# A change to a kernel

A Trainium2 kernel in raw Bass for eight cores. Each change is traced through the code before it is run; then its result is given, and at the end why.

## The inputs

From the reference program:

~~~python
D_MODEL = 1024
BATCH = 1
SEQ = 1024
DEPTH = 1
CTX_LEN = 256
GRID_W = 64
POOL_WIDTH = D_MODEL
POOL_GROUPS = 4
POOL_GROUP_DIM = POOL_WIDTH // POOL_GROUPS
POOL_WINDOWS = (2, 4, 8, 16)
N_HEADS = 16
QK_NOPE = 128
QK_ROPE = 64
V_DIM = 128
Q_LORA = 256
KV_LORA = 128
MLA_WIDTH = N_HEADS * V_DIM
ROPE_THETA = 10000.0
Q_BLOCK = 128
NORM_EPS = 1e-6
IN_SPLITS = (POOL_WIDTH, POOL_WIDTH, Q_LORA, KV_LORA + QK_ROPE, MLA_WIDTH, D_MODEL, D_MODEL)
IN_WIDTH = sum(IN_SPLITS)
kernel_name = "hybrid_pool_mla_prefix_dit_block"
_drawn_inputs = setup_inputs
def setup_inputs(seed: int = 0) -> dict:
    key = jax.random.key(seed)
    ks = jax.random.split(key, 20)
    f32 = jnp.float32
    n = lambda k, shape, s: jax.random.normal(k, shape, f32) * s
    return {
        "x": n(ks[0], (BATCH, SEQ, D_MODEL), 1.0),
        "c": n(ks[1], (BATCH, D_MODEL), 1.0),
        "ctx": n(ks[2], (BATCH, CTX_LEN, D_MODEL), 1.0),
        "c_ctx": n(ks[3], (D_MODEL,), 1.0),
        "ada_w": n(ks[4], (DEPTH, D_MODEL, 3 * D_MODEL), D_MODEL ** -0.5),
        "ada_b": n(ks[5], (DEPTH, 3 * D_MODEL), 0.02),
        "norm_g": 1.0 + n(ks[6], (DEPTH, D_MODEL), 0.05),
        "w_in": n(ks[7], (DEPTH, D_MODEL, IN_WIDTH), D_MODEL ** -0.5),
        "b_gate": n(ks[8], (DEPTH, 2 * D_MODEL), 0.02),
        "w_pool": n(ks[9], (DEPTH, POOL_GROUPS, POOL_GROUP_DIM, POOL_GROUP_DIM), POOL_GROUP_DIM ** -0.5),
        "pool_scale": 1.0 + n(ks[10], (DEPTH, POOL_WIDTH), 0.1),
        "q_norm_g": 1.0 + n(ks[11], (DEPTH, Q_LORA), 0.05),
        "w_qb": n(ks[12], (DEPTH, Q_LORA, N_HEADS * (QK_NOPE + QK_ROPE)), Q_LORA ** -0.5),
        "kv_norm_g": 1.0 + n(ks[13], (DEPTH, KV_LORA), 0.05),
        "w_kvb": n(ks[14], (DEPTH, KV_LORA, N_HEADS * (QK_NOPE + V_DIM)), KV_LORA ** -0.5),
        "w_proj_pool": n(ks[15], (DEPTH, POOL_WIDTH, D_MODEL), POOL_WIDTH ** -0.5),
        "w_proj_mla": n(ks[16], (DEPTH, MLA_WIDTH, D_MODEL), MLA_WIDTH ** -0.5),
        "w_out": n(ks[17], (DEPTH, D_MODEL, D_MODEL), D_MODEL ** -0.5),
        "final_g": 1.0 + n(ks[18], (D_MODEL,), 0.05),
    }
def setup_inputs(seed=0):
    import zlib
    import numpy as np
    out = dict(_drawn_inputs(seed))
    spreads = {}
    factors = {'ctx': 8.0,
     'ada_b': 4.093,
     'norm_g': 2.679,
     'b_gate': 8.0,
     'q_norm_g': 8.0,
     'kv_norm_g': 8.0}
    for name, (base, spread) in spreads.items():
        noise = np.random.default_rng([zlib.crc32(name.encode()), seed]).standard_normal(out[name].shape)
        drawn = base * np.exp(spread * noise) if base else spread * noise
        out[name] = __import__('jax').numpy.asarray(drawn.astype(out[name].dtype))
    for name, factor in factors.items():
        out[name] = (out[name] * factor).astype(out[name].dtype)
    return out
~~~

## The kernel

This version passes the check below. Parts that the changes do not touch are left out, as marked.

~~~python
from contextlib import ExitStack
import numpy as np
import concourse.bass as bass
from concourse import mybir
F32 = mybir.dt.float32
F32R = mybir.dt.float32r
BF16 = mybir.dt.bfloat16
ACT = mybir.ActivationFunctionType
ALU = mybir.AluOpType
AX_X = mybir.AxisListType.X
CORES = 8
P = 128
D = 1024
KT = D // P
SEQ = 1024
CTX = 256
XT = SEQ // P
CT = CTX // P
NKT = XT + CT
KEYS = NKT * P
BANK = 512
HEADS = 16
# ... lines 23 to 26 left out
ROPE = 64
RH = ROPE // 2
# ... lines 29 to 31 left out
KVL = 128
KVW = KVL + ROPE
WINDOWS = (2, 4, 8, 16)
GROUPS = len(WINDOWS)
GD = D // GROUPS
HALO = max(WINDOWS) // 2
LO_ROWS = 32
HALO_ROWS = 2 * LO_ROWS
QKT = KT // 4
# ... lines 41 to 50 left out
V_END = 43
PW = 2048
# ... lines 53 to 59 stand in the diff
STEP_UNITS = [[("gm", 0)], [("mix", 0), ("gp", 0)], [("gp", 1)], [("gm", 1)], [("pp", 0)], [("pp", 1)],
              [("mp", 0)], [("pm", 0), ("pm", 1)], [("gm", 2)], [("mp", 1)], [("gm", 3)], [("pm", 2)], [("pm", 3)],
# ... lines 62 to 64 left out
UNIT_PIECES = {"gm": 2, "gp": 2, "mp": 2, "mm": 2, "pp": 2, "pm": 1, "mix": 1, "wo": 4, "gate": 0}
RAW_KINDS = ("scale", "shift", "x", "qn", "qr", "kb", "mix", "gate")
# ... lines 67 to 73 stand in the diff
    pieces = list(FIRST_PIECES)
    for units in STEP_UNITS + [TAIL_UNITS]:
# ... lines 76 to 79 left out
    return pieces
PIECES = stream_order()
# ... lines 82 to 88 stand in the diff
def unit_pieces(unit):
    kind, n = unit
    return [(kind, n * UNIT_PIECES[kind] + j) for j in range(UNIT_PIECES[kind])]
def step_pieces(h):
    units = STEP_UNITS[h] if h < HEADS else TAIL_UNITS if h == HEADS else []
    pieces = [p for u in units for p in unit_pieces(u) if p in SPLIT_AT]
    if HALVED in units:
        del pieces[0]
# ... lines 97 to 103 stand in the diff
def lo_on_pool(p):
    return p in POOL_LOW
# ... lines 106 to 134 left out
W_USES = w_uses()
W_AT = {u: n for n, u in enumerate(W_USES)}
W_BANK = [(n + (n > W_AT["o", PAIRS - 1]) + (n > W_AT["pm", 6])) % 2 for n in range(len(W_USES))]
# ... lines 138 to 155 stand in the diff
ROW_AT = {r: n for n, r in enumerate(ROWS)}
# ... lines 157 to 165 left out
        self.engine, self.sem, self.n = engine, sem, 0
# ... lines 167 to 170 left out
def mm3(nc, out, ah, al, bh, bl, first, last):
    nc.tensor.matmul(out, ah, bh, start=first, stop=False)
    nc.tensor.matmul(out, ah, bl, start=False, stop=False)
    return nc.tensor.matmul(out, al, bh, start=False, stop=last)
def build_program(nc, k):
    with ExitStack() as ctx:
        def sb(name, shape, dt=F32, place=ctx):
            return place.enter_context(nc.sbuf_tensor(name, shape, dt))
        def sem(name):
            return ctx.enter_context(nc.semaphore(name))
        ident = sb("ident", [P, P])
        ones = sb("ones", [P, 1])
# ... lines 183 to 189 left out
        mod_shift = sb("mod_shift", [P, KT, 2])
        gain = sb("gain", [P, KT, 2])
        ssq = sb("ssq", [P, NKT + 1])
        rms = sb("rms", [P, NKT + 1])
        rstd = sb("rstd", [P, NKT + 1])
# ... lines 195 to 208 left out
        whi = sb("whi", [P, NH, PW], F32R)
# ... lines 210 to 220 stand in the diff
            xTH = sb("xTH", [P, XB, BANK], F32R, place)
# ... lines 222 to 230 left out
        ctokL = sb("ctokL", [P, NKT, KVL], F32R)
        with ExitStack() as place:
            wkv = sb("wkv", [P, KT, KVW], place=place)
            kv = sb("kv", [P, NKT, KVW], place=place)
            cn = sb("cn", [P, NKT, KVL], place=place)
            kr = sb("kr", [P, NKT, ROPE], place=place)
        qtH = sb("qtH", [P, HEADS, P], F32R)
        qtL = sb("qtL", [P, HEADS, P], F32R)
        q2T = sb("q2T", [P, HEADS, P], F32R)
        with ExitStack() as place:
            xr = sb("xr", [P, D], place=place)
            xh = sb("xh", [P, D], place=place)
        hTH = sb("hTH", [P, KT, P], F32R)
        hTL = sb("hTL", [P, KT, P], F32R)
        with ExitStack() as early:
            with ExitStack() as place:
                wx = sb("wx", [P, KT, 2, KVW], F32R, place)
# ... lines 248 to 250 left out
            with ExitStack() as place:
                q2 = sb("q2", [P, HEADS, 2, ROPE], F32R, place)
# ... lines 253 to 265 stand in the diff
            qnT = sb("qnT", [P, QLT, P], place=early)
            with ExitStack() as place:
# ... lines 268 to 299 left out
        psS = ctx.enter_context(nc.psum_tensor("psS", [P, 3 * BANK], F32))
        psT = [ctx.enter_context(nc.psum_tensor(f"psT{b}", [P, BANK], F32)) for b in range(2)]
        psO = ctx.enter_context(nc.psum_tensor("psO", [P, BANK], F32))
        psW = [ctx.enter_context(nc.psum_tensor(f"psW{b}", [P, BANK], F32)) for b in range(2)]
        const_in = sem("const_in")
        kv_in = sem("kv_in")
        halo_in = sem("halo_in")
        win_in = sem("win_in")
# ... lines 308 to 319 left out
        xh_zero = sem("xh_zero")
# ... lines 321 to 331 left out
        scale_rdy = sem("scale_rdy")
        shift_rdy = sem("shift_rdy")
        wg_rdy = sem("wg_rdy")
        wgH_rdy = sem("wgH_rdy")
        wgL_rdy = sem("wgL_rdy")
        ssq_rdy = sem("ssq_rdy")
        rms_rdy = sem("rms_rdy")
# ... lines 339 to 358 stand in the diff
        lsq_rdy = sem("lsq_rdy")
# ... lines 360 to 395 left out
        def lo(p):
            return wlo[:, AT[p] % NR, :]
        def hi(p):
            return whi[:, SPLIT_AT[p] % NH, :]
# ... lines 400 to 427 left out
        def x_tile(t):
            return raw(("x", t // 2))[:, (t % 2) * D:(t % 2 + 1) * D]
# ... lines 430 to 436 left out
        def t_freed(n):
            return n + 1 - sum(1 for u in T_USES[:n + 1] if u[0] == "qn")
        def s_bank(b):
            return psS[:, b * BANK:(b + 1) * BANK]
        def end_bank(i):
# ... lines 442 to 455 stand in the diff
            for c in range(0, PW, step):
                cols = slice(c, c + step)
                last = engine.tensor_tensor(lo(p)[:, cols], raw(p)[:, cols], hi(p)[:, cols].bitcast(F32), ALU.subtract)
# ... lines 459 to 462 left out
        def _(sp):
            def piece(p):
                i = AT[p]
                if i >= NR:
# ... lines 467 to 473 stand in the diff
                        sp.wait_ge(gate_used, 2 * (j + 1))
                    else:
                        wait_used(sp, old)
                source = k.xk[p[1]] if p[0] == "x" else k.stream[STREAM_AT[p]]
                sp.dma_start(raw(p), source).then_inc(raw_in[i % NR], 16)
            def row_of(r):
                n = ROW_AT[r]
                if n == 0:
                    sp.wait_ge(hTL_rdy, 1)
                if n >= 2:
# ... lines 484 to 496 stand in the diff
                if p == ("gm", 2):
                    sp.wait_ge(l_ps, L_END)
                    sp.dma_start(wv[:], k.wv).then_inc(wv_in, 16)
# ... lines 500 to 504 left out
                if p == ("gate", 3):
                    wait_used(sp, ("pp", 3))
# ... lines 507 to 511 left out
            for c, half_rdy in enumerate((out0_rdy, out1_rdy)):
                sp.wait_ge(half_rdy, 1)
                cc = slice(c * BANK, (c + 1) * BANK)
                sp.dma_start(k.out[:, cc], resg[:, cc]).then_inc(out_done, 16)
            sp.wait_ge(out_done, 32)
        @block.gpsimd
        def _(pool):
            def low(p):
                if p in SPLIT_AT and lo_on_pool(p):
                    low_part(nc.gpsimd, p, POOL_PARTS).then_inc(lo_pool, 1)
# ... lines 522 to 527 stand in the diff
                q = slice(j * QKT, (j + 1) * QKT)
                nc.gpsimd.tensor_tensor(wg[:, q, :], wkv[:, q, :], gain[:, q, 1:2].to_broadcast([P, QKT, KVW]),
                                        ALU.mult).then_inc(wg_rdy, 1)
                pool.wait_ge(wg_rdy, 5 + j)
                nc.gpsimd.tensor_copy(wc[:, q, 0, :], wg[:, q, :]).then_inc(wgH_rdy, 1)
# ... lines 533 to 542 stand in the diff
            for t in range(0, NKT, 2):
                last = nc.gpsimd.tensor_tensor(ctokL[:, t:t + 2, :], cn[:, t:t + 2, :],
                                               ctokH[:, t:t + 2, :].bitcast(F32), ALU.subtract)
            last.then_inc(ctokL_rdy, 1)
            half = HEADS // 2
            pool.wait_ge(q2H_rdy, 1)
            nc.gpsimd.tensor_tensor(q2[:, 0:half, 1, :], qr[:, 0:half, :], q2[:, 0:half, 0, :].bitcast(F32),
                                    ALU.subtract).then_inc(q2L_rdy, 1)
# ... lines 551 to 555 left out
        def _(act):
            settle = Settled(act, act_step)
            def copy(out, x, scale=1.0):
                return nc.scalar.activation(out, x, ACT.Copy, scale=scale)
            def high(p):
# ... lines 561 to 564 left out
                copy(hi(p), raw(p)).then_inc(hi_rdy, 1)
            def ada_rows(m):
                act.wait_ge(rows_ps, m + 1)
                j = m % 4
                if m == 4:
                    act.wait_ge(ada_ps, 4)
                copy(ada_row[:, j * GD:(j + 1) * GD], s_bank(j % 2 if m < 4 else 2)[:, 0:GD]).then_inc(rows_rdy, 1)
            def turned_x(n):
                act.wait_ge(t_ps, n + 1)
# ... lines 574 to 590 stand in the diff
                copy(cTH[:, t0 * P:t1 * P], s_bank(u % 3)[:, 0:(t1 - t0) * P]).then_inc(l_act, 1)
            act.wait_ge(vt_in, 16)
            nc.scalar.activation(th_c[:].rearrange("p a j -> p j a"),
                                 vt[:, V_C:V_C + 2 * KT].rearrange("p (j a) -> p j a", j=2), ACT.Tanh, scale=0.5
# ... lines 595 to 608 stand in the diff
                    wait_raw(act, ("x", t // 2))
                    src = x_tile(t)
                else:
# ... lines 612 to 618 stand in the diff
                                     ).then_inc(ssq_rdy, 1)
            def root(t0, n, done):
                act.wait_ge(ssq_rdy, done)
# ... lines 622 to 632 stand in the diff
                turned_x(2 * t)
# ... lines 634 to 645 stand in the diff
            high(("u", 0))
            act.wait_ge(kvb_ps, 1)
            copy(kvrow[0:2, :], psO[0:2, 0:KVW]).then_inc(kvrow_rdy, 1)
            act.wait_ge(w_ps, W_AT["qa", 0] + 1)
# ... lines 650 to 656 stand in the diff
                copy(qnope[:, 4 * n:4 * n + 4, :], psT[T_AT["qn", n] % 2][:].rearrange("p (a n) -> p a n", n=P)
# ... lines 658 to 663 left out
            nc.scalar.activation(lrms[:], lss[:], ACT.Sqrt, scale=1.0 / KVL, bias=eps[:, 0:1]).then_inc(lrms_rdy, 1)
# ... lines 665 to 673 left out
            for u in range(L_KR, L_Q):
# ... lines 675 to 677 left out
                copy(k2L[:, t0 * P:(t0 + 2) * P], b[:, 2 * P:4 * P]).then_inc(l_act, 1)
            for n in range(HEADS // 4):
                if n == 1:
                    act.wait_ge(qr_rdy, 2)
                    copy(q2[:, :, 0, :], qr[:]).then_inc(q2H_rdy, 1)
                u = L_Q + n
                act.wait_ge(l_ps, u + 1)
# ... lines 685 to 691 stand in the diff
                    act.wait_ge(t_ps, T_PT + 3 * h)
                nc.scalar.activation(E[:], psS[:, 0:KEYS], ACT.Exp, bias=nmax[:, h:h + 1], accum_out=sums[:, h:h + 1]
# ... lines 694 to 729 left out
            for h in range(HEADS):
# ... lines 731 to 741 left out
                first = 0 if h == LATE_STEP else 2 if h == 1 else 1
# ... lines 743 to 780 left out
        def _(dve):
            settle = Settled(dve, dve_step)
            tt, stt, ts = nc.vector.tensor_tensor, nc.vector.scalar_tensor_tensor, nc.vector.tensor_scalar
            def sub_hi(out, x, h):
                return tt(out, x, h.bitcast(F32), ALU.subtract)
            def low(p):
                if p in SPLIT_AT and not lo_on_pool(p):
                    low_part(nc.vector, p).then_inc(lo_dve, 1)
# ... lines 789 to 802 left out
            def turned_x(n):
                dve.wait_ge(t_hi, n + 1)
                sub_hi(xTL[:, n % XB, :], psT[n % 2][:], xTH[:, n % XB, :]).then_inc(t_free, 1)
            def modulation(m):
                dve.wait_ge(ada_ps, m + 1)
                q = slice(m % 4 * QKT, (m % 4 + 1) * QKT)
                bias = (V_SC if m < 4 else V_SH) + m % 4 * QKT
                out = (mod_scale if m < 4 else mod_shift)[:, q, :]
                parts = turned_rows(m).rearrange("p (a j) -> p a j", j=2)
                step = stt(out=out, in0=parts, scalar=0.5,
                           in1=vt[:, bias:bias + QKT].unsqueeze(2).to_broadcast([P, QKT, 2]), op0=ALU.mult,
                           op1=ALU.add)
                if m >= 4:
                    step.then_inc(shift_rdy, 1)
                    return
                settle(step)
                ng = V_NG + m * QKT
                stt(out=gain[:, q, :], in0=out, scalar=1.0,
                    in1=vt[:, ng:ng + QKT].unsqueeze(2).to_broadcast([P, QKT, 2]), op0=ALU.add, op1=ALU.mult
                    ).then_inc(scale_rdy, 1)
                dve.wait_ge(scale_rdy, m + 1)
            def gained_weights(m):
                if m == 0:
                    dve.wait_ge(kv_in, 16)
                q = slice(m * QKT, (m + 1) * QKT)
                tt(wg[:, q, :], wkv[:, q, :], gain[:, q, 0:1].to_broadcast([P, QKT, KVW]), ALU.mult
                   ).then_inc(wg_rdy, 1)
            def gained_low(m):
# ... lines 831 to 882 stand in the diff
                turned_x(2 * t + 1)
                if t - 1 in SHIFT_AT:
# ... lines 885 to 907 stand in the diff
            dve.wait_ge(kvb_ps, 2)
            settle(nc.vector.tensor_copy(kvb[:].rearrange("p a n -> p (a n)"), s_bank(2)[:, 0:2 * KVW]))
            latents_of(NKT - 1)
            dve.wait_ge(w_ps, W_AT["qnT", 0] + 1)
# ... lines 912 to 918 stand in the diff
            def branch_in(g):
                dve.wait_ge(w_ps, W_AT["u", g] + 1)
                ts(pooled[:, g * GD:(g + 1) * GD], bank(("u", g))[:, 0:GD], cinv[:, g:g + 1], None, ALU.mult
                   ).then_inc(w_free, 1)
            dve.wait_ge(lsq_rdy, 1)
            nc.vector.tensor_reduce(lss[:], lsq[:], AX_X, ALU.add).then_inc(lss_rdy, 1)
# ... lines 925 to 930 left out
            first, second = kv[:, 0:XT, KVL:KVL + RH], kv[:, 0:XT, KVL + RH:KVW]
# ... lines 932 to 969 left out
            def query_rotary(n):
                dve.wait_ge(t_ps, T_AT["q2", n] + 1)
                nc.vector.tensor_copy(q2T[:, 4 * n:4 * n + 4, :],
                                      psT[T_AT["q2", n] % 2][:].rearrange("p (a n) -> p a n", n=P)).then_inc(t_free, 1)
            query_low(0)
            half = HEADS // 2
            dve.wait_ge(q2H_rdy, 1)
            sub_hi(q2[:, half:, 1, :], qr[:, half:, :], q2[:, half:, 0, :]).then_inc(q2L_rdy, 1)
# ... lines 978 to 980 left out
            query_rotary(1)
# ... lines 982 to 988 stand in the diff
                nc.vector.tensor_reduce(nmax[:, h:h + 1], psS[:, 0:KEYS], AX_X, ALU.max, negate=True
# ... lines 990 to 1135 left out
            ts(resg[:, 0:BANK], resg[:, 0:BANK], frms[:, 2:3], None, ALU.mult).then_inc(out0_rdy, 1)
        @block.tensor
        def _(pe):
            mm = nc.tensor.matmul
            def turn(out, x):
                return nc.tensor.transpose(out, x, ident[:])
            def w_bank(use):
                n = used_before(use)
                if n is not None:
# ... lines 1145 to 1152 stand in the diff
                        pe.wait_ge(t_free, t_freed(old))
                return psT[n % 2]
            def l_bank(u):
# ... lines 1156 to 1158 left out
                return s_bank(u % 3)
            def turn_rows(m):
# ... lines 1161 to 1167 stand in the diff
                    last = mm(turned_rows(m)[:, 2 * i:2 * (i + 1)], ada_row[:, o * P:(o + 1) * P], pick[:], start=True,
                              stop=True)
                last.then_inc(ada_ps, 1)
            def ada(m):
                p = ("scale" if m < 4 else "shift", m % 4)
                wait_raw(pe, p)
                if m == 0:
                    pe.wait_ge(cond32_rdy, 1)
                if m in (2, 3) or m > 4:
                    pe.wait_ge(rows_rdy, m - 1 if m < 4 else m)
                ps = s_bank(m % 2 if m < 4 else 2)
                for kt in range(KT):
                    q = slice(kt % QUADS * QUAD, (kt % QUADS + 1) * QUAD)
# ... lines 1181 to 1265 stand in the diff
            for kt in range(KT):
                last = mm(psO[0:2, 0:KVW], mod_shift[:, kt, :], wkv[:, kt, :], start=(kt == 0), stop=(kt == KT - 1))
# ... lines 1268 to 1270 left out
            pe.wait_ge(hTL_rdy, 1)
# ... lines 1272 to 1276 left out
            last.then_inc(w_ps, 1)
# ... lines 1278 to 1284 left out
            pe.wait_ge(w_free, W_AT["qa", 0] + 1)
# ... lines 1286 to 1297 stand in the diff
                    ps = l_bank(u)
# ... lines 1299 to 1302 left out
            pe.wait_ge(w_free, W_AT["qnT", 0] + 1)
# ... lines 1304 to 1346 left out
            for n in range(HEADS // 4):
                ps = t_bank(T_AT["q2", n])
                for i in range(4):
# ... lines 1350 to 1358 stand in the diff
                else:
                    pe.wait_ge(l_act, L_END)
                    pe.wait_ge(l_dve, l_dve_count(L_END - 1))
                    pe.wait_ge(t_free, t_freed(T_AT["q2", HEADS // 4 - 1]))
# ... lines 1363 to 1514 left out
def rope_tables():
    half = ROPE // 2
# ... lines 1517 to 1522 left out
def windows(core):
    own = np.arange(core * P, (core + 1) * P)
    halo = np.concatenate([own[0] - HALO + np.arange(HALO), own[-1] + 1 + np.arange(HALO)])
    win = np.zeros((P, 2, GROUPS, P), np.float32)
# ... lines 1527 to 1539 left out
def kernel(x, c, ctx, c_ctx, ada_w, ada_b, norm_g, w_in, b_gate, w_pool, pool_scale, q_norm_g, w_qb,
# ... lines 1541 to 1558 left out
            return feature_tiles(ada_w, 0, KT, {"shift": 0, "scale": D}[kind] + j * GD, GD)
# ... lines 1560 to 1594 left out
    for core in range(CORES):
        order = [(core + i) % XT for i in range(XT)]
        tiles = [x[t * P:(t + 1) * P] for t in order] + [ctx[t * P:(t + 1) * P] for t in range(CT)]
        xh = np.zeros((HALO_ROWS, D), np.float32)
# ... lines 1599 to 1605 left out
        win, cinv = windows(core)
# ... lines 1607 to 1618 left out
~~~

## The check

Each version is built for the chip and then run in the instruction-level simulator with its race detector on. The run must end, and the outputs must be finite and agree with the reference within bounds. A version can fail by a data race, a semaphore race, a deadlock, NaN or inf, wrong values, a read of memory that it has not written, or a refusal by the build. The simulator fills memory that was never written with NaN and refuses most reads of bytes that still belong to an earlier tile.

## Change 1, to the kernel above

~~~diff
--- before.py
+++ after.py
@@ -53,7 +53,8 @@
 NR = 5
 NH = 4
 WARM_UP = 14
-WARM_BETWEEN = (8, 8, 8, 12)
+WARM_TOKENS = (24, 20)
+WARM_SCALE = 8
 XB = 4
 QUADS, QUAD = 4, P // 4
 POOL_PARTS = 4
@@ -67,7 +68,7 @@
 GATE_AFTER = {("gm", 3): 0, ("pm", 2): 1, ("pm", 3): 2, ("mm", 0): 3}
 GATE_STEPS = (11, 12, 13, 14)
 LATE_STEP = 12
-FIRST_PIECES = [("scale", 0), ("scale", 1), ("scale", 2), ("scale", 3), ("x", 0), ("x", 1), ("shift", 0), ("x", 2),
+FIRST_PIECES = [("x", 0), ("scale", 0), ("scale", 1), ("scale", 2), ("scale", 3), ("x", 1), ("shift", 0), ("x", 2),
                 ("shift", 1), ("x", 3), ("shift", 2), ("x", 4), ("shift", 3), ("qa", 0), ("u", 0), ("qn", 0),
                 ("qn", 1), ("qr", 0), ("u", 1), ("kb", 0), ("u", 2), ("u", 3)]
 def stream_order():
@@ -82,7 +83,7 @@
 AT = {p: i for i, p in enumerate(PIECES)}
 SPLIT = [p for p in PIECES if p[0] not in RAW_KINDS]
 SPLIT_AT = {p: j for j, p in enumerate(SPLIT)}
-HIGH_AFTER = {9: [("qa", 0)]}
+HIGH_AFTER = {NKT - 1: [("qa", 0)]}
 HALVES = [p for p in PIECES if p[0] in ("gm", "gp", "mp", "mm", "pp", "wo") and p[1] % UNIT_PIECES[p[0]] < (
     2 if p[0] == "wo" else 1)]
 HALF_AT = {p: n for n, p in enumerate(HALVES)}
@@ -97,7 +98,7 @@
     if h + 1 < HEADS and HALVED in STEP_UNITS[h + 1]:
         pieces.append(unit_pieces(HALVED)[0])
     return pieces
-POOL_LOW = {("qa", 0), ("u", 0), ("u", 1), ("u", 2)}
+POOL_LOW = {("u", 0), ("u", 1), ("u", 2)}
 for _h in range(HEADS):
     POOL_LOW.update(step_pieces(_h)[0::2])
 POOL_LOW.update([("mm", 3), ("pm", 6), ("wo", 0), ("wo", 1)])
@@ -138,18 +139,17 @@
 def used_before(use):
     n = W_AT[use]
     return max((i for i in range(n) if W_BANK[i] == W_BANK[n]), default=None)
-T_USES = [("x", n) for n in range(2 * NKT)] + [("win", n) for n in range(4)]
+T_USES = [("x", n) for n in range(2 * NKT)]
 T_USES += [("qn", n) for n in range(HEADS // 4)] + [("q2", n) for n in range(HEADS // 4)]
 T_AT = {u: n for n, u in enumerate(T_USES)}
 T_PT = len(T_USES)
-T_ELSEWHERE = [T_AT["win", n] for n in (2, 3)]
 PT_CHUNKS = ((0, 4), (4, 8), (8, NKT))
 LATENT_CHUNKS = PT_CHUNKS
 L_KR = len(LATENT_CHUNKS)
 L_Q = L_KR + NKT // 2
 L_END = L_Q + HEADS // 4
-SHIFT_AT = (3, 5, 7, 9)
-HALO_AT = 7
+SHIFT_AT = (4, 6, 8, 9)
+SQUARES = [0, NKT] + list(range(1, NKT))
 END_PARTS = ((0, BANK), (BANK, BANK + BANK // 2), (BANK + BANK // 2, D))
 S_CHUNKS = ((0, 512), (512, 1024), (1024, KEYS))
 ROWS = [("mix", 0), ("mix", 1), ("mp", 0), ("mp", 1), ("mm", 0), ("mm", 1)]
@@ -210,11 +210,11 @@
         with ExitStack() as place:
             qnope = sb("qnope", [P, HEADS, P], place=place)
         wv = sb("wv", [P, HEADS, VD])
+        with ExitStack() as place:
+            hT = sb("hT", [P, KT, P], place=place)
         pooled = sb("pooled", [P, D])
         with ExitStack() as place:
             ada_row = sb("ada_row", [P, D], place=place)
-        with ExitStack() as place:
-            hT = sb("hT", [P, KT, P], place=place)
         row = sb("row", [P, 2, BANK])
         with ExitStack() as place:
             wc = sb("wc", [P, KT, 2, KVW], F32R, place)
@@ -253,13 +253,19 @@
             sb("wx_place", [P, 2 * KT * KVW], place=early)
             with ExitStack() as place:
                 wg = sb("wg", [P, KT, KVW], place=place)
-            gtH = sb("gtH", [P, 2, KT, P], F32R, early)
-            gtL = sb("gtL", [P, 2, KT, P], F32R, early)
+            with ExitStack() as place:
+                ws = sb("ws", [P, GROUPS, KT, P], place=place)
+            gtH1 = sb("gtH1", [P, 2, KT, P], F32R, early)
+            gtL1 = sb("gtL1", [P, 2, KT, P], F32R, early)
             th_c = sb("th_c", [P, KT, 2], place=early)
-            xrH = sb("xrH", [P, D], F32R, early)
-            xrL = sb("xrL", [P, D], F32R, early)
-            xhH = sb("xhH", [P, D], F32R, early)
-            win = sb("win", [P, 2, GROUPS * P], F32R, early)
+            with ExitStack() as place:
+                xrH = sb("xrH", [P, D], F32R, place)
+                xrL = sb("xrL", [P, D], F32R, place)
+                xhH = sb("xhH", [P, D], F32R, place)
+                win = sb("win", [P, 2, GROUPS * P], F32R, place)
+            gtH0 = sb("gtH0", [P, 2, KT, P], F32R, early)
+            gtL0 = sb("gtL0", [P, 2, KT, P], F32R, early)
+            gtH, gtL = (gtH0, gtH1), (gtL0, gtL1)
             with ExitStack() as place:
                 kvb = sb("kvb", [P, 2, KVW], place=place)
             qr = sb("qr", [P, HEADS, ROPE], place=early)
@@ -339,20 +345,25 @@
         xr_rdy = sem("xr_rdy")
         xrH_rdy = sem("xrH_rdy")
         xrL_rdy = sem("xrL_rdy")
+        xh_rdy = sem("xh_rdy")
+        xhH_rdy = sem("xhH_rdy")
         xhL_rdy = sem("xhL_rdy")
         t_ps = sem("t_ps")
         t_hi = sem("t_hi")
         t_free = sem("t_free")
         qn_free = sem("qn_free")
         win_ps = sem("win_ps")
-        win_free = sem("win_free")
+        win_act = sem("win_act")
+        win_dve = sem("win_dve")
+        own_ps = sem("own_ps")
+        own_free = sem("own_free")
         w_ps = sem("w_ps")
         w_free = sem("w_free")
-        hT_ps = sem("hT_ps")
         hT_rdy = sem("hT_rdy")
         hTH_rdy = sem("hTH_rdy")
         hTL_rdy = sem("hTL_rdy")
         gtH_rdy = sem("gtH_rdy")
+        gtL_rdy = sem("gtL_rdy")
         kvb_ps = sem("kvb_ps")
         kvrow_rdy = sem("kvrow_rdy")
         kv_rdy = sem("kv_rdy")
@@ -442,14 +453,9 @@
             c0, c1 = END_PARTS[i]
             return s_bank(i)[:, 0:c1 - c0]
         def turned_rows(m):
-            place = (psO[:], psW[0][:], psW[1][:], s_bank(2))[m] if m < 4 else psO[:]
-            return place[:, 0:2 * QKT]
-        def window_bank(n):
-            if n in (2, 3):
-                return s_bank(n % 2)
-            return (psW if n in (4, 5) else psT)[n % 2][:]
-        def window_sums(n, kt):
-            return window_bank(n)[:, kt % 2 * 2 * P:(kt % 2 + 1) * 2 * P].rearrange("p (g n) -> p g n", g=2)
+            return psO[:, 0:2 * QKT]
+        def window_sums(kt):
+            return psW[kt % 2][:].rearrange("p (g n) -> p g n", g=GROUPS)
         def low_part(engine, p, parts=1):
             engine.wait_ge(hi_rdy, SPLIT_AT[p] + 1)
             step = PW // parts
@@ -467,7 +473,7 @@
                     kind, j = old = PIECES[i - NR]
                     if kind == "x":
                         sp.wait_ge(t_ps, 4 * (j + 1))
-                        sp.wait_ge(ssq_rdy, 2 * (j + 1) + (2 * j > HALO_AT))
+                        sp.wait_ge(ssq_rdy, 2 * j + 3)
                         if j == 0:
                             sp.wait_ge(xr_rdy, 1)
                     elif kind == "gate":
@@ -484,13 +490,12 @@
                     sp.wait_ge(w_free, W_AT[ROWS[n - 2]] + 1)
                 sp.dma_start(row[:, n % 2, :], k.rows[n:n + 1, :].to_broadcast([P, BANK])).then_inc(row_in[n % 2], 16)
             sp.dma_start(vt[:], k.vt).then_inc(vt_in, 16)
+            sp.dma_start(ident[:], k.ident).then_inc(const_in, 16)
             for p in PIECES:
-                if p == ("scale", 1):
-                    sp.dma_start(ident[:], k.ident).then_inc(const_in, 16)
-                if p == ("x", 0):
+                if p == ("scale", 0):
+                    sp.dma_start(xh[0:HALO_ROWS, :], k.xh).then_inc(halo_in, 16)
+                if p == ("scale", 2):
                     sp.dma_start(wkv[:], k.wkv).then_inc(kv_in, 16)
-                if p == ("x", 4):
-                    sp.dma_start(xh[0:HALO_ROWS, :], k.xh).then_inc(halo_in, 16)
                 if p == ("qr", 0):
                     sp.dma_start(kcs[:], k.kcs).then_inc(tab_in, 16)
                     sp.dma_start(cinv[:], k.cinv).then_inc(tab_in, 16)
@@ -522,6 +527,8 @@
             nc.gpsimd.memset(ones[:], 1.0).then_inc(ones_rdy, 1)
             pool.wait_ge(ones_rdy, 1)
             nc.gpsimd.memset(xhH[HALO_ROWS:P, :].bitcast(F32), 0.0).then_inc(xh_zero, 1)
+            pool.wait_ge(const_in, 16)
+            pool.dma_start(win[:], k.win).then_inc(win_in, 16)
             pool.wait_ge(xh_zero, 1)
             pool.wait_ge(wgL_rdy, 4)
             for j in range(4):
@@ -533,10 +540,6 @@
                 pool.wait_ge(wgH_rdy, 5 + j)
                 nc.gpsimd.tensor_tensor(wc[:, q, 1, :], wg[:, q, :], wc[:, q, 0, :].bitcast(F32), ALU.subtract
                                         ).then_inc(wgL_rdy, 1)
-            pool.wait_ge(xrH_rdy, 1)
-            pool.dma_start(win[:], k.win).then_inc(win_in, 16)
-            nc.gpsimd.tensor_tensor(xrL[:], xr[:], xrH[:].bitcast(F32), ALU.subtract).then_inc(xrL_rdy, 1)
-            low(("qa", 0))
             low(("u", 0))
             low(("u", 1))
             pool.wait_ge(ctokH_rdy, 1)
@@ -574,17 +577,17 @@
                 if n >= XB:
                     act.wait_ge(w_ps, (n - XB) // 2 + 1)
                 copy(xTH[:, n % XB, :], psT[n % 2][:]).then_inc(t_hi, 1)
-            def windowed(pair):
-                for n in range(4 * pair, 4 * pair + 4):
-                    if pair:
-                        act.wait_ge(win_ps, n - 3)
-                    else:
-                        act.wait_ge(t_ps, T_AT["win", n] + 1)
-                    if pair and n == 4:
-                        act.wait_ge(w_ps, W_AT["u", 1] + 1)
-                    for kt in (n % 4 * 2, n % 4 * 2 + 1):
-                        nc.scalar.activation(gtH[:, :, kt, :], window_sums(n, kt), ACT.Identity, scale=gain[:, kt, 0:1]
-                                             ).then_inc(gtH_rdy, 1)
+            def window_out(kt):
+                act.wait_ge(win_ps, kt + 1)
+                copy(ws[:, :, kt, :], window_sums(kt)).then_inc(win_act, 1)
+            def gained_window(pair, kt):
+                if pair == 0:
+                    act.wait_ge(win_act, KT // 2)
+                    act.wait_ge(win_dve, KT // 2)
+                else:
+                    act.wait_ge(gtL_rdy, KT)
+                nc.scalar.activation(gtH[pair][:, :, kt, :], ws[:, 2 * pair:2 * pair + 2, kt, :], ACT.Identity,
+                                     scale=gain[:, kt, 0:1]).then_inc(gtH_rdy, 1)
             def latents_out(u):
                 act.wait_ge(l_ps, u + 1)
                 t0, t1 = LATENT_CHUNKS[u]
@@ -595,14 +598,6 @@
                                  ).then_inc(th_c_rdy, 1)
             act.wait_ge(eps_rdy, 1)
             nc.scalar.activation(frms[:, 2:3], eps[:], ACT.Sqrt)
-            for j in range(4):
-                ada_rows(j)
-            for j in range(4):
-                act.wait_ge(wg_rdy, j + 1)
-                q = slice(j * QKT, (j + 1) * QKT)
-                copy(wx[:, q, 0, :], wg[:, q, :]).then_inc(wgH_rdy, 1)
-            turned_x(0)
-            turned_x(1)
             def square(t):
                 rows = P
                 if t < NKT:
@@ -612,7 +607,7 @@
                     act.wait_ge(halo_in, 16)
                     rows = HALO_ROWS
                     src = xh[0:rows, :]
-                n = t + (t > HALO_AT) if t < NKT else HALO_AT + 1
+                n = SQUARES.index(t)
                 if n:
                     act.wait_ge(ssq_rdy, n)
                 nc.scalar.activation(junk[0:rows, :], src, ACT.Square, accum_out=ssq[0:rows, t:t + 1]
@@ -622,11 +617,37 @@
                 rows = P if t0 < NKT else HALO_ROWS
                 nc.scalar.activation(rms[0:rows, t0:t0 + n], ssq[0:rows, t0:t0 + n], ACT.Sqrt, scale=1.0 / D,
                                      bias=eps[0:rows, 0:1]).then_inc(rms_rdy, 1)
+            def weights_high(j):
+                act.wait_ge(wg_rdy, j + 1)
+                q = slice(j * QKT, (j + 1) * QKT)
+                copy(wx[:, q, 0, :], wg[:, q, :]).then_inc(wgH_rdy, 1)
+            square(0)
+            root(0, 1, 1)
+            turned_x(0)
+            square(NKT)
+            root(NKT, 1, 2)
+            act.wait_ge(xr_rdy, 1)
+            copy(xrH[:], xr[:]).then_inc(xrH_rdy, 1)
+            rows = slice(0, HALO_ROWS)
+            act.wait_ge(xh_rdy, 1)
+            copy(xhH[rows, :], xh[rows, :]).then_inc(xhH_rdy, 1)
+            turned_x(1)
+            window_out(0)
             turned_x(2)
+            window_out(2)
+            square(1)
+            root(1, 1, 3)
+            ada_rows(0)
             turned_x(3)
-            square(0)
-            square(1)
-            root(0, 2, 2)
+            window_out(4)
+            ada_rows(1)
+            window_out(6)
+            weights_high(0)
+            weights_high(1)
+            ada_rows(2)
+            weights_high(2)
+            ada_rows(3)
+            weights_high(3)
             for t in range(2, NKT):
                 if t in SHIFT_AT:
                     ada_rows(4 + SHIFT_AT.index(t))
@@ -634,12 +655,12 @@
                 turned_x(2 * t + 1)
                 square(t)
                 if t % 2:
-                    root(t - 1, 2, t + 1 + (t > HALO_AT))
-                if t == HALO_AT:
-                    square(NKT)
-                    root(NKT, 1, t + 2)
+                    root(t - 1, 2, t + 2)
+                if t > 2:
+                    gained_window(0, t - 3)
                 for p in HIGH_AFTER.get(t, ()):
                     high(p)
+            gained_window(0, KT - 1)
             act.wait_ge(xrL_rdy, 1)
             act.wait_ge(hT_rdy, 1)
             copy(hTH[:], hT[:]).then_inc(hTH_rdy, 1)
@@ -650,7 +671,6 @@
             settle(nc.scalar.activation(junk[:, 0:QL], bank(("qa", 0))[:, 0:QL], ACT.Square, accum_out=qss[:, 0:1]))
             nc.scalar.activation(qss[:, 1:2], qss[:, 0:1], ACT.Sqrt, scale=1.0 / QL, bias=eps[:, 0:1]
                                  ).then_inc(qrms_rdy, 1)
-            windowed(0)
             high(("u", 1))
             def query(n):
                 act.wait_ge(t_ps, T_AT["qn", n] + 1)
@@ -685,7 +705,8 @@
                 nc.scalar.activation(qtH[:, 4 * n:4 * n + 4, :], s_bank(u % 3).rearrange("p (a n) -> p a n", a=4),
                                      ACT.Identity, scale=vt[:, V_KG:V_KG + 1]).then_inc(l_act, 1)
             high(("u", 3))
-            windowed(1)
+            for kt in range(KT):
+                gained_window(1, kt)
             def exponent(h):
                 act.wait_ge(nmax_rdy, h + 1)
                 if h:
@@ -831,52 +852,72 @@
                 q = slice(m * QKT, (m + 1) * QKT)
                 dve.wait_ge(wgH_rdy, m + 1)
                 sub_hi(wx[:, q, 1, :], wg[:, q, :], wx[:, q, 0, :]).then_inc(wgL_rdy, 1)
-            for j in range(4):
-                modulation(j)
-            for j in range(4):
-                gained_weights(j)
-                if j:
-                    gained_low(j - 1)
-            gained_low(3)
-            turned_x(0)
-            turned_x(1)
             def latents_of(t):
                 dve.wait_ge(w_ps, W_AT["kv", t] + 1)
                 ps = bank(("kv", t))
                 settle(ts(kv[:, t, :], ps[:, 0:KVW], rstd[:, t:t + 1], None, ALU.mult))
                 stt(out=kv[:, t, :], in0=ps[:, KVW:2 * KVW], scalar=rstd[:, t:t + 1], in1=kv[:, t, :], op0=ALU.mult,
                     op1=ALU.add).then_inc(w_free, 1)
-            def windowed(pair):
-                for n in range(4 * pair, 4 * pair + 4):
-                    dve.wait_ge(gtH_rdy, 2 * n + 2)
-                    for kt in (n % 4 * 2, n % 4 * 2 + 1):
-                        last = stt(out=gtL[:, :, kt, :], in0=window_sums(n, kt), scalar=gain[:, kt, 0:1],
-                                   in1=gtH[:, :, kt, :].bitcast(F32), op0=ALU.mult, op1=ALU.subtract)
-                    last.then_inc(win_free if pair else t_free, 1)
+            def window_out(kt):
+                dve.wait_ge(win_ps, kt + 1)
+                nc.vector.tensor_copy(ws[:, :, kt, :], window_sums(kt)).then_inc(win_dve, 1)
+            def gained_window(pair, kt):
+                dve.wait_ge(gtH_rdy, pair * KT + kt + 1)
+                stt(out=gtL[pair][:, :, kt, :], in0=ws[:, 2 * pair:2 * pair + 2, kt, :], scalar=gain[:, kt, 0:1],
+                    in1=gtH[pair][:, :, kt, :].bitcast(F32), op0=ALU.mult, op1=ALU.subtract).then_inc(gtL_rdy, 1)
+            def own_out(n):
+                dve.wait_ge(own_ps, n + 1)
+                nc.vector.tensor_copy(hT[:, 4 * n:4 * n + 4, :], psT[n][:].rearrange("p (a n) -> p a n", n=P)
+                                      ).then_inc(own_free, 1)
             def own_tokens(j):
                 dve.wait_ge(shift_rdy, j + 1)
-                if j == 0:
-                    dve.wait_ge(hT_ps, 1)
                 for kt in range(j * QKT, (j + 1) * QKT):
-                    last = ts(hT[:, kt, :], psS[:, kt * P:(kt + 1) * P], gain[:, kt, 0:1], mod_shift[:, kt, 0:1],
-                              ALU.mult, ALU.add)
+                    last = ts(hT[:, kt, :], hT[:, kt, :], gain[:, kt, 0:1], mod_shift[:, kt, 0:1], ALU.mult, ALU.add)
                 if j == 3:
                     last.then_inc(hT_rdy, 1)
             def inverse_rms(t0, n):
                 rows = P if t0 < NKT else HALO_ROWS
                 settle(nc.vector.reciprocal(rstd[0:rows, t0:t0 + n], rms[0:rows, t0:t0 + n]))
+            def weights(m):
+                modulation(m)
+                gained_weights(m)
+                gained_low(m)
+            dve.wait_ge(rms_rdy, 1)
+            inverse_rms(0, 1)
+            ts(xr[:], x_tile(0), rstd[:, 0:1], None, ALU.mult).then_inc(xr_rdy, 1)
+            turned_x(0)
+            rows = slice(0, HALO_ROWS)
+            dve.wait_ge(rms_rdy, 2)
+            inverse_rms(NKT, 1)
+            ts(xh[rows, :], xh[rows, :], rstd[rows, NKT:NKT + 1], None, ALU.mult).then_inc(xh_rdy, 1)
+            dve.wait_ge(xr_rdy, 1)
+            dve.wait_ge(xrH_rdy, 1)
+            sub_hi(xrL[:], xr[:], xrH[:]).then_inc(xrL_rdy, 1)
+            r = slice(LO_ROWS, HALO_ROWS)
+            dve.wait_ge(xhH_rdy, 1)
+            sub_hi(xhH[r, :], xh[r, :], xhH[r, :]).then_inc(xhL_rdy, 1)
+            turned_x(1)
+            window_out(1)
             turned_x(2)
+            window_out(3)
             turned_x(3)
-            dve.wait_ge(rms_rdy, 1)
-            inverse_rms(0, 2)
+            window_out(5)
+            weights(0)
+            window_out(7)
+            own_out(0)
+            own_out(1)
+            weights(1)
+            dve.wait_ge(rms_rdy, 3)
+            inverse_rms(1, 1)
+            weights(2)
+            weights(3)
             latents_of(0)
-            ts(xr[:], x_tile(0), rstd[:, 0:1], None, ALU.mult).then_inc(xr_rdy, 1)
-            dve.wait_ge(xr_rdy, 1)
-            nc.vector.tensor_copy(xrH[:], xr[:]).then_inc(xrH_rdy, 1)
+            latents_of(1)
+            dve.wait_ge(own_free, 2)
             for t in range(2, NKT):
-                if t > 2:
+                if t > 3:
                     if t % 2 == 0:
-                        dve.wait_ge(rms_rdy, t // 2)
+                        dve.wait_ge(rms_rdy, t // 2 + 2)
                         inverse_rms(t - 2, 2)
                     latents_of(t - 2)
                 turned_x(2 * t)
@@ -885,23 +926,18 @@
                     j = SHIFT_AT.index(t - 1)
                     modulation(4 + j)
                     own_tokens(j)
-                if t == HALO_AT + 1:
-                    rows = slice(0, HALO_ROWS)
-                    dve.wait_ge(rms_rdy, NKT // 2)
-                    inverse_rms(NKT, 1)
-                    settle(ts(xh[rows, :], xh[rows, :], rstd[rows, NKT:NKT + 1], None, ALU.mult))
-                    settle(nc.vector.tensor_copy(xhH[rows, :], xh[rows, :]))
-                    r = slice(LO_ROWS, HALO_ROWS)
-                    sub_hi(xhH[r, :], xh[r, :], xhH[r, :]).then_inc(xhL_rdy, 1)
-                for p in HIGH_AFTER.get(t, ()):
-                    low(p)
+                if t > 3:
+                    gained_window(0, t - 4)
             modulation(7)
             own_tokens(3)
-            dve.wait_ge(rms_rdy, NKT // 2 + 1)
+            low(("qa", 0))
+            dve.wait_ge(hTH_rdy, 1)
+            sub_hi(hTL[:], hT[:], hTH[:]).then_inc(hTL_rdy, 1)
+            dve.wait_ge(rms_rdy, NKT // 2 + 2)
             inverse_rms(NKT - 2, 2)
             latents_of(NKT - 2)
-            dve.wait_ge(hTH_rdy, 1)
-            sub_hi(hTL[:], hT[:], hTH[:]).then_inc(hTL_rdy, 1)
+            gained_window(0, KT - 2)
+            gained_window(0, KT - 1)
             dve.wait_ge(qrms_rdy, 1)
             settle(nc.vector.reciprocal(qss[:, 2:3], qss[:, 1:2]))
             ts(qn[:], bank(("qa", 0))[:, 0:QL], qss[:, 2:3], None, ALU.mult).then_inc(w_free, 1)
@@ -912,7 +948,6 @@
             for i in range(QLT):
                 last = ts(qnT[:, i, :], bank(("qnT", 0))[:, i * P:(i + 1) * P], qgs[:, i:i + 1], None, ALU.mult)
             last.then_inc(w_free, 1)
-            windowed(0)
             dve.wait_ge(w_free, W_AT["kv", NKT - 1] + 1)
             tt(kv[:, 0:XT, :], kv[:, 0:XT, :], kvb[:, 0:1, :].to_broadcast([P, XT, KVW]), ALU.add)
             tt(kv[:, XT:, :], kv[:, XT:, :], kvb[:, 1:2, :].to_broadcast([P, CT, KVW]), ALU.add).then_inc(kv_rdy, 1)
@@ -982,7 +1017,8 @@
             query_low(3)
             query_rotary(2)
             query_rotary(3)
-            windowed(1)
+            for kt in range(KT):
+                gained_window(1, kt)
             low(("u", 3))
             def maximum(h):
                 dve.wait_ge(s_ps, h + 1)
@@ -1145,8 +1181,10 @@
                     pe.wait_ge(w_free, n + 1)
                 return bank(use)
             def t_bank(n):
-                if n >= 2:
-                    old = n - 4 if n - 2 in T_ELSEWHERE else n - 2
+                if n in (4, 5):
+                    pe.wait_ge(own_free, n - 3)
+                elif n >= 2:
+                    old = n - 2
                     if old < T_PT and T_USES[old][0] == "qn":
                         pe.wait_ge(qn_free, T_USES[old][1] + 1)
                     else:
@@ -1161,7 +1199,9 @@
                 pe.wait_ge(rows_rdy, m + 1)
                 if m == 0:
                     pe.wait_ge(pick_rdy, 1)
-                if m > 4:
+                elif m < 5:
+                    pe.wait_ge(scale_rdy, m)
+                else:
                     pe.wait_ge(shift_rdy, m - 4)
                 for i in range(QKT):
                     o = m % 4 * QKT + i
@@ -1181,85 +1221,103 @@
                     last = mm(ps[q, 0:GD], cond32[:, kt, :], raw(p)[:, kt * GD:(kt + 1) * GD], start=(kt < QUADS),
                               stop=(kt >= KT - QUADS))
                 last.then_inc(rows_ps, 1)
-                if 0 < m < 4:
-                    turn_rows(m - 1)
             def warm(n):
                 for _ in range(n):
-                    mm(psT[1][:, 0:P], ones[:].to_broadcast([P, P]), ones[:].to_broadcast([P, P]), start=True,
+                    mm(s_bank(2)[:, 0:P], ones[:].to_broadcast([P, P]), ones[:].to_broadcast([P, P]), start=True,
                        stop=True)
             pe.wait_ge(ones_rdy, 1)
             warm(WARM_UP)
-            for m in range(4):
-                ada(m)
-                warm(WARM_BETWEEN[m])
-            def latents_of(t):
-                if t:
+            def latents_of(t, tiles=range(KT)):
+                if t > 1:
                     pe.wait_ge(wgL_rdy, 4 if t < XT else 8)
                 pe.wait_ge(t_free, 2 * t + 2)
                 w = wx if t < XT else wc
                 ps = w_bank(("kv", t))
-                for kt in range(KT):
-                    if t == 0 and kt % QKT == 0:
+                for kt in tiles:
+                    if t < 2 and kt % QKT == 0:
                         pe.wait_ge(wgL_rdy, kt // QKT + 1)
                     b, f = (2 * t + kt // 4) % XB, slice(kt % 4 * P, (kt % 4 + 1) * P)
                     mm(ps[:, 0:2 * KVW], xTH[:, b, f], w[:, kt].rearrange("p a n -> p (a n)"), start=(kt == 0),
                        stop=False)
                     last = mm(ps[:, 0:KVW], xTL[:, b, f], w[:, kt, 0, :], start=False, stop=(kt == KT - 1))
-                last.then_inc(w_ps, 1)
-            def turn_tokens(t):
+                if KT - 1 in tiles:
+                    last.then_inc(w_ps, 1)
+            def turn_tokens(t, halves=range(2)):
                 wait_raw(pe, ("x", t // 2))
-                for half in range(2):
+                for half in halves:
                     ps = t_bank(2 * t + half)
                     for f in range(4):
                         kt = 4 * half + f
                         last = turn(ps[:, f * P:(f + 1) * P], x_tile(t)[:, kt * P:(kt + 1) * P])
                     last.then_inc(t_ps, 1)
+            def window(kt):
+                if kt == 0:
+                    pe.wait_ge(win_in, 16)
+                    pe.wait_ge(xrL_rdy, 1)
+                    pe.wait_ge(xh_zero, 1)
+                    pe.wait_ge(xhL_rdy, 1)
+                if kt > 1:
+                    pe.wait_ge(win_dve if kt % 2 else win_act, kt // 2)
+                c, ps = slice(kt * P, (kt + 1) * P), psW[kt % 2]
+                mm(ps[:], xrH[:, c], win[:, 0, :], start=True, stop=False)
+                mm(ps[:], xrL[:, c], win[:, 0, :], start=False, stop=False)
+                mm(ps[:], xhH[:, c], win[:, 1, :], start=False, stop=True).then_inc(win_ps, 1)
+            def turn_own(n):
+                pe.wait_ge(t_free, n + 3)
+                for f in range(4):
+                    kt = 4 * n + f
+                    last = turn(psT[n][:, f * P:(f + 1) * P], xr[:, kt * P:(kt + 1) * P])
+                last.then_inc(own_ps, 1)
             pe.wait_ge(const_in, 16)
             turn_tokens(0)
+            warm(WARM_TOKENS[0])
+            turn_tokens(1, range(0, 1))
+            warm(WARM_TOKENS[1])
+            for kt in range(4):
+                window(kt)
+            ada(0)
+            turn_tokens(1, range(1, 2))
+            window(4)
+            window(5)
+            ada(1)
+            turn_rows(0)
+            window(6)
+            window(7)
+            turn_rows(1)
+            turn_own(0)
+            turn_own(1)
+            warm(WARM_SCALE)
+            ada(2)
+            warm(WARM_SCALE)
+            turn_rows(2)
+            warm(WARM_SCALE)
+            ada(3)
+            pe.wait_ge(win_act, KT // 2)
+            pe.wait_ge(win_dve, KT // 2)
+            latents_of(0, range(0, 2))
             turn_rows(3)
-            turn_tokens(1)
+            latents_of(0, range(2, 6))
+            latents_of(1, range(0, 6))
+            latents_of(0, range(6, KT))
+            latents_of(1, range(6, KT))
             for t in range(2, NKT):
-                latents_of(t - 2)
+                if t > 3:
+                    latents_of(t - 2)
                 if t in SHIFT_AT:
                     ada(4 + SHIFT_AT.index(t))
                 if t - 1 in SHIFT_AT:
                     turn_rows(4 + SHIFT_AT.index(t - 1))
-                if t == 4:
-                    pe.wait_ge(xr_rdy, 1)
-                    for kt in range(KT):
-                        last = turn(psS[:, kt * P:(kt + 1) * P], xr[:, kt * P:(kt + 1) * P])
-                    last.then_inc(hT_ps, 1)
                 turn_tokens(t)
             turn_rows(7)
             latents_of(NKT - 2)
-            def windowed(n):
-                pair = n // 4
-                if n in (0, 1):
-                    t_bank(T_AT["win", n])
-                if n == 4:
-                    pe.wait_ge(w_free, W_AT["qr", 1] + 1)
-                if n in (6, 7):
-                    pe.wait_ge(t_free, t_freed(T_AT["q2", n - 4]))
-                ps = window_bank(n)
-                for i in range(2):
-                    kt = n % 4 * 2 + i
-                    c, q = slice(kt * P, (kt + 1) * P), slice(2 * pair * P, 2 * (pair + 1) * P)
-                    out = ps[:, 2 * i * P:2 * (i + 1) * P]
-                    mm(out, xrH[:, c], win[:, 0, q], start=True, stop=False)
-                    mm(out, xrL[:, c], win[:, 0, q], start=False, stop=False)
-                    last = mm(out, xhH[:, c], win[:, 1, q], start=False, stop=True)
-                last.then_inc(win_ps if pair else t_ps, 1)
             def branch_in(g):
                 p = ("u", g)
                 wait_lo(pe, p)
-                if g < 2:
-                    pe.wait_ge(t_free, T_AT["win", 3] + 1)
-                else:
-                    pe.wait_ge(win_free, 4)
+                pe.wait_ge(gtL_rdy, KT * (g // 2 + 1))
                 ps = w_bank(p)
                 for kt in range(KT):
                     w = slice(kt * GD, (kt + 1) * GD)
-                    last = mm3(nc, ps[:, 0:GD], gtH[:, g % 2, kt, :], gtL[:, g % 2, kt, :], hi(p)[:, w], lo(p)[:, w],
+                    last = mm3(nc, ps[:, 0:GD], gtH[g // 2][:, g % 2, kt, :], gtL[g // 2][:, g % 2, kt, :], hi(p)[:, w], lo(p)[:, w],
                                kt == 0, kt == KT - 1)
                 last.then_inc(w_ps, 1)
             pe.wait_ge(shift_rdy, 4)
@@ -1286,12 +1344,6 @@
             for i in range(QLT):
                 last = turn(ps[:, i * P:(i + 1) * P], qn[:, i * P:(i + 1) * P])
             last.then_inc(w_ps, 1)
-            pe.wait_ge(xrL_rdy, 1)
-            pe.wait_ge(xhL_rdy, 1)
-            pe.wait_ge(xh_zero, 1)
-            pe.wait_ge(win_in, 16)
-            for n in range(4):
-                windowed(n)
             def turn_latents():
                 pe.wait_ge(cn_rdy, 1)
                 for u in range(L_KR):
@@ -1350,9 +1402,6 @@
                     last = turn(ps[:, i * P:(i + 1) * P],
                                 q2[:, 4 * n + i, :, :].rearrange("p a b -> p (a b)").bitcast(F32))
                 last.then_inc(t_ps, 1)
-                if n % 2:
-                    windowed(n + 3)
-                    windowed(n + 4)
             def scores(h):
                 if h:
                     pe.wait_ge(e_rdy, h)
~~~

### Trace

1. The hunks in order.
- Constants: `WARM_TOKENS`; `("x", 0)` streamed first; `HIGH_AFTER` at t = 9; `POOL_LOW` loses `qa`.
- `T_USES` loses "win"; `SHIFT_AT` is (4, 6, 8, 9); `SQUARES` gives the order of the squares.
- SBUF: `hT` now lies under `pooled`. `ws` [P,4,8,128] comes after `wg` in a closed `place`, then `gtH1`, `gtL1`. `xrH`, `xrL`, `xhH` and `win` are in a closed `place` under `gtH0`, `gtL0`.
- Semaphores: `win_act`, `win_dve`, `own_ps`, `own_free`, `xh_rdy`, `xhH_rdy`, `gtL_rdy` are new; `win_free` and `hT_ps` go.
- PSUM: window sums in `psW`, turned rows in `psO`, own tokens in `psT`, warm-up in `s_bank(2)`.
- SP: `ident`, `xh` and `wkv` load earlier. Pool: `win` loads earlier; `xrL` and `qa` low leave Pool.
- ACT, DVE and PE: the opening is reordered; windows run early and their gain is applied per kt.

2. Start-up, as a deadlock question. PE `turn_tokens(0)` gives t_ps 2. ACT does `square(0)`, `root(0, 1, 1)` and `turned_x(0)`; DVE makes `xr`, then `turned_x(0)`, so t_free reaches 1. That admits half 2 of `turn_tokens(1, range(0, 1))`.
Window 0 needs `xrL_rdy` and `xhL_rdy`. These need `halo_in`, whose DMA stands before `("scale", 0)` in SP's order. Nothing in that chain waits on PE beyond t_ps 1.

3. Middle of the start-up. Window 2 waits win_act 1 (`window_out(0)`, after ACT's `turned_x(1)`, t_ps 2). Window 3 waits win_dve 1. Window 4 waits win_act 2, which follows `turned_x(2)` at t_ps 3, already given. `turn_rows(0)` waits rows_rdy 1: ACT reaches `ada_rows(0)` after `root(1, 1, 3)`, with rows_ps 1 from `ada(0)`.
`turn_rows(1)` waits scale_rdy 1, given by DVE `weights(0)`. Its `gained_low(0)` needs wgH_rdy 1, which ACT gives after `window_out(6)`; window 6 precedes `turn_rows(1)` on PE. `turn_own(0)` needs t_free 3 and `turn_own(1)` 4; DVE has done `turned_x(3)` by then. The chain closes.

4. End of the start-up. `latents_of(0, range(0, 2))` needs wgL_rdy 1. `turn_rows(3)` needs rows_rdy 4 and scale_rdy 3, neither of which depends on latents. The later tiles need wgL_rdy 2, 3 and 4, which `weights(1)` to `weights(3)` give. SP's reload over `x 0` needs t_ps 4 and `ssq_rdy` 2*0+3 = 3; both come. No cycle.

5. PSUM banks. For n = 4, 5 `t_bank` waits `own_free` 1 and 2, counted after DVE's copies of `psT`. `psW` passes from windows to `("kv", 0)` behind `pe.wait_ge(win_act, KT // 2)` and `pe.wait_ge(win_dve, KT // 2)`. `psO` is reused behind `scale_rdy`, m, or `shift_rdy`. The warm-ups write `s_bank(2)`, whose later writer is also PE. These hold.

6. `hT` and `ada_row`. They no longer share bytes, which the early `own_out` requires. `hT` lies under `pooled`, written only after the hT uses have led to `w_ps` of `u`. `hTH` lies over `xr`; ACT writes it after `hT_rdy`, which follows `own_ps`. Closed.

7. `gtH0`/`gtL0` over `xrH`, `xrL`, `xhH`, `win`: 4 x 4096 = 16384 bytes in both layouts. ACT's first write waits win_act 4 and win_dve 4; each was counted after a `win_ps`, so all eight windows' matmuls have read those bytes. Closed.

8. `ws` against `gtH1`/`gtL1`: `ws` is 4*8*128*4 = 16384 bytes. `gtH1` covers groups 0-1 and `gtL1` groups 2-3. ACT's pair-1 write of `gtH1` waits `gtL_rdy` 8, when all pair-0 reads are over. `gtL[1][:, a, kt]` falls exactly on `ws[:, 2 + a, kt]`, read by the same instruction, after ACT's read through `gtH_rdy`. This sharing works.

9. `ws` against `wg`. The printed lines are `with ExitStack() as place:` / `wg = sb(...)`, closed, then a second `with ExitStack() as place:` / `ws = sb(...)`. A tensor is freed on leaving its context, so both begin right after `wx_place`. `wg` is 8*192*4 = 6144 bytes: all of ws group 0 (4096) and kt 0 to 3 of group 1. Formerly `gtH` took these bytes, but only when the windows ran after the kv tiles. Are the two lifetimes now apart?

10. They are not. `window_out(0)` to `window_out(7)` fill `ws` before most of `weights(m)`. DVE's `gained_weights(0)` writes wg bytes 0-1536, which is ws group 0, kt 0-2. m = 1 takes 1536-3072 (kt 3-5); m = 2 takes 3072-4608 (kt 6, 7 and group 1 kt 0); m = 3 the rest up to 6144.
Those DVE writes come after ACT's window copies: windows 4 and 6 on PE wait for win_act 2 and 3 ahead of the turned rows, and the last copy precedes ACT's `rows_rdy` 3. The values are simply overwritten.

11. The readers. Pool does `pool.wait_ge(wgL_rdy, 4)` and then writes `wg[:, q, :]` for the context, j = 0 to 3, chained on `wg_rdy` 5 + j and `wgH_rdy` 5 + j. At t = 3 ACT runs `gained_window(0, 0)`, waiting only on win_act 4 and win_dve 4, and reads `ws[:, 0:2, 0, :]`: bytes 0-512 and 4096-4608. Pool writes 0-1536 at j = 0 and 3072-4608 at j = 2.
Is there an edge? ACT's other waits there are t_ps, w_ps, ssq_rdy and raw arrivals. PE waits wgL_rdy 8 only in `latents_of(t)` for t >= 8, too late. Pool waits on nothing from ACT's gained windows. So no line orders Pool's write with ACT's read. DVE's `gained_window(0, 0)` at t = 4 reads the same bytes, equally unordered with Pool.

12. With any timing the group 0 sums are gone as well: gt of group 0 would be built from weights, finite and wrong. The bytes ACT reads as `ws` were last written under `wg`, which an ownership check might also refuse. The engines run independently and need a semaphore between them, as the Trainium skill's architecture page states, so the Pool/ACT pair is a race in its own right.

13. The remaining places. `gained_window(0, 7)` on ACT has no dependence on the DVE tail. DVE's `low(("qa", 0))` comes after ACT's `high` at t = 9. `branch_in` waits gtL_rdy 8 and 16. Nothing else suspicious.

14. Ranking. The space under `wg` and `ws` is shared while both are live. The first thing a race detector should meet is Pool's context write of `wg` against ACT's (and DVE's) read of `ws`, which no wait orders. Wrong values, or a refusal of bytes owned by the other tensor, are the alternatives behind it. The forecast is a data race.

Verdict before the run: it fails with a data race (chance of passing: 7 in 100).

### Result

The version failed with a data race.

~~~text
RaceCondition: Single-core race (core 0)
READ(ws) without proper synchronization with prior op WRITE(wg) which is Pool instruction #9, but this READ is only synchronized with Pool instructions through #6.
Prior Instruction I-217 :  PL TensorTensor wait:S[wgL_rdy]>=4 out=[dt.float32@wg_set:[[1536, 128], [1, 384]]] in=[dt.float32@wkv_set:[[1536, 128], [1, 384]], dt.float32@gain_set+1:[[16, 128], [2, 2], [0, 192]]] op=AluOpType.mult  update:S[wg_rdy]++1
Current Instruction I-438 : ACT Activation wait:S[win_dve]>=4 out=[dt.float32r@gtH0_set:[[2048, 128], [1024, 2], [1, 128]]] in=[dt.float32@ws_set:[[4096, 128], [1024, 2], [1, 128]], 0, dt.float32@gain_set:[[16, 128], [1, 1]], 0] func=ActivationFunctionType.Identity  update:S[gtH_rdy]++1
~~~

## Trying a fix

Steps 9 to 11 found this. I-217 is Pool's context write of `wg` bytes 1536 to 3071, counted by `wg_rdy`; I-438 is ACT's read of `ws[:, 0:2, kt, :]`, waiting on `win_dve` 4. `ws` needs bytes apart from `wg`, since a wait would still leave its sums overwritten.

~~~diff
--- before.py
+++ after.py
@@ -233,4 +233,6 @@
             wkv = sb("wkv", [P, KT, KVW], place=place)
             kv = sb("kv", [P, NKT, KVW], place=place)
+            with ExitStack() as before_cn:
+                wg = sb("wg", [P, KT, KVW], place=before_cn)
             cn = sb("cn", [P, NKT, KVL], place=place)
             kr = sb("kr", [P, NKT, ROPE], place=place)
@@ -252,6 +254,4 @@
                 q2 = sb("q2", [P, HEADS, 2, ROPE], F32R, place)
             sb("wx_place", [P, 2 * KT * KVW], place=early)
-            with ExitStack() as place:
-                wg = sb("wg", [P, KT, KVW], place=place)
             with ExitStack() as place:
                 ws = sb("ws", [P, GROUPS, KT, P], place=place)
~~~

`wg` takes 6144 bytes under `cn` and `kr`, which total 7680, so no space total grows. PE waits for `wgL_rdy` 8 before the context latents, and `kv_rdy` follows them, so the last `wg` read precedes normalised latents. `ws` keeps the reuse by `gtH1` and `gtL1` that step 8 orders. The risks are a left-out early write of `cn` or `kr`, which is unlikely, and a second fault in the reordered opening. Chance of passing: 80 in 100.

The patched version passed the check.

The pass confirms that `wg` can lie under `cn` and `kr`, with `ws` off its bytes. The patched version was not run on a chip. The patch cures the fault and gives up nothing of the change. The cause misreads I-217: `[[1536, 128], [1, 384]]` has no offset and a row step of 1536 elements, so the write is j = 0, bytes 0 to 1535. That `cn` and `kr` are written late rests on left-out lines.

## Why change 1 failed

The architecture page gives the rule: engines run in parallel and need a semaphore for shared memory. Before the change `gtH` held these bytes, and the windows followed `latents_of(NKT - 2)`, which waits `wgL_rdy` 8.

A chip would be harmed: ACT passes `wg_rdy` 4 in `weights_high(3)` before reading `ws`, so DVE's `wg` writes have already replaced group 0 and kt 0-3 of group 1, whatever Pool does.

The trace in hindsight. Steps 9 and 11 decided it.

Step 10 is false in "Those DVE writes come after ACT's window copies: windows 4 and 6 on PE wait for win_act 2 and 3 ahead of the turned rows". `turn_rows(0)` stands before `window(6)`, so of ACT's copies `gained_weights(0)` is sure to follow only `window_out(0)` and `window_out(2)`. Its bytes 0-1535 are kt 0-2, so the overlapping copies are still ordered.

Step 12 is short in naming only "group 0 sums"; kt 0-3 of group 1 go too. Its doubt over a refusal is not settled: the checker reported the race. The wrong values were not run; the patched version separates the two tensors, so it lacks them.

To carry over. When a change makes a tensor live earlier, check each tensor that shares its bytes, and look for an order, across every engine that uses them, that puts the last use of one tensor before the first write of the other.
